# A change to a kernel

A Trainium2 kernel in raw Bass. Each change is traced through the code before it is run; then its result is given, and at the end why.

## The inputs

From the reference program:

~~~python
D_MODEL = 1024
BATCH = 1
SEQ = 128
DEPTH = 2
DEC_BATCH = 1
DEC_SEQ = 512
PAST_LEN = 128
GRID_W = 64
HEAD_DIM = 64
BRANCH_W = 256
N_BRANCH = 4
CHUNK = 128
GMLP_GROUPS = 4
CONV_W = 31
RWKV_HEADS = 4
N_DIR = 2
DECAY_LORA = 64
ICL_LORA = 64
GATE_LORA = 128
ATT_HEADS = 4
KV_HEADS = 2
Q_PER_KV = ATT_HEADS // KV_HEADS
WINDOW = 128
BLOCK = 128
ROPE_BASE = 10000.0
ATT_SCALE = HEAD_DIM ** -0.5
NEG_INF = -1e30
N_GROUPS = 4
EXPERTS_PER_GROUP = 4
N_EXPERTS = N_GROUPS * EXPERTS_PER_GROUP
TOP_K = 2
EXPERT_FF = 256
N_MOD = 6
RMS_EPS = 1e-6
LN_EPS = 1e-5
GN_EPS = 64e-5
SPLIT_SIZES = (BRANCH_W, BRANCH_W, BRANCH_W, BRANCH_W, BRANCH_W, BRANCH_W, BRANCH_W, N_DIR * DECAY_LORA, N_DIR * ICL_LORA, GATE_LORA, ATT_HEADS * HEAD_DIM, KV_HEADS * HEAD_DIM, KV_HEADS * HEAD_DIM)
IN_COLS = sum(SPLIT_SIZES)
kernel_name = 'hybrid_prefix_diffusion_step'
~~~

The reference program's inputs, by name, type and shape:

~~~text
x_prompt: float32 [1, 128, 1024]
x_sample: float32 [1, 512, 1024]
cache_k: float32 [1, 2, 128, 2, 64]
cache_v: float32 [1, 2, 128, 2, 64]
state_rwkv: float32 [1, 2, 2, 4, 64, 64]
c: float32 [1, 1024]
c_ctx: float32 [1024]
norm1_g: float32 [2, 1024]
norm2_g: float32 [2, 1024]
final_norm_g: float32 [1024]
w_mod: float32 [2, 1024, 6144]
b_mod: float32 [2, 6144]
w_in: float32 [2, 1024, 2688]
gmlp_ln_g: float32 [2, 256]
gmlp_ws: float32 [2, 4, 128, 128]
gmlp_bs: float32 [2, 4, 128]
conv_w: float32 [2, 31, 256]
conv_b: float32 [2, 256]
conv_ln_g: float32 [2, 256]
conv_ln_b: float32 [2, 256]
rwkv_w0: float32 [2, 2, 256]
rwkv_w2: float32 [2, 2, 64, 256]
rwkv_a0: float32 [2, 2, 256]
rwkv_a2: float32 [2, 2, 64, 256]
rwkv_g2: float32 [2, 128, 256]
rwkv_kk: float32 [2, 256]
rwkv_ka: float32 [2, 256]
rwkv_rk: float32 [2, 4, 64]
rwkv_lnx_g: float32 [2, 256]
rwkv_lnx_b: float32 [2, 256]
attn_sink: float32 [2, 4]
w_gate: float32 [2, 1024, 4096]
b_gate: float32 [2, 4096]
w_branch: float32 [2, 4, 256, 1024]
w_out: float32 [2, 1024, 1024]
w_rg: float32 [2, 1024, 4]
b_rg: float32 [2, 4]
w_re: float32 [2, 1024, 16]
b_re: float32 [2, 16]
w_e_gate: float32 [2, 16, 1024, 256]
w_e_up: float32 [2, 16, 1024, 256]
w_e_down: float32 [2, 16, 256, 1024]
~~~

## The kernel

This version passes the check below. Parts that the changes do not touch are left out, as marked.

~~~python
from contextlib import ExitStack
import numpy as np
import concourse.bass as bass
from concourse import mybir
F32 = mybir.dt.float32
F32R = mybir.dt.float32r
ALU = mybir.AluOpType
ACT = mybir.ActivationFunctionType
AX = mybir.AxisListType
P = 128
D = 1024
DEPTH = 2
KT = D // P
NB = 5
LAT = NB - 1
TOK = NB * P
W = 256
FT = W // P
HD = 64
# ... lines 20 to 24 left out
OUTS = LINE - 2 * PAD
LAT_OUT = P + PAD
EG = NE // 4
LEVELS = 7
SLOT = KT * 512
# ... lines 30 to 35 left out
SLOTS_MOD, SLOTS_IN, SLOTS_BEHIND, SLOTS_BACK, SLOTS_OUT = 4, 6, 16, KT, 2
AT_IN = SLOTS_MOD
AT_BEHIND = AT_IN + SLOTS_IN
AT_BACK = AT_BEHIND + SLOTS_BEHIND
AT_OUT = AT_BACK + SLOTS_BACK
SLOTS = AT_OUT + SLOTS_OUT
RING = 2
HALF = TOK // 2
PIECES = KT * 4 * 2
STAGES = 4
STEPS = [(0, 0), (1, 4), (2, 3), (3, 2), (4, 1)]
GMLP_PARTS, CONV_PARTS, LN_PARTS, ATT_PARTS, STEP_PARTS = 4, 22, 4, 5, 19
# ... lines 48 to 51 left out
ATT_AT = LN_AT + LN_PARTS
SCAN_AT = ATT_AT + NB * ATT_PARTS
# ... lines 54 to 60 left out
        bank = 6 + n % 2
# ... lines 62 to 74 left out
def closed(n):
    return n + (n < len(PARTS) and PARTS[n][2])
# ... lines 77 to 93 left out
def fields(sizes):
    at, out = 0, {}
    for name, n in sizes:
        out[name] = (at, n)
        at += n
    return out, at
# ... lines 100 to 102 left out
ROWS, NROWS = fields([("gmlp_g", W), ("conv_g", W), ("conv_lb", W), ("w0", 2 * W), ("a0", 2 * W), ("kkw", W), ("ka", W),
                      ("rk", W), ("lnx_g", W), ("lnx_b", W), ("sink", 4), ("br", 20)])
# ... lines 105 to 126 stand in the diff
    "gate_mm": 2 * PIECES, "sig_done": 2 * PIECES, "gates_kept": 16 * PIECES // STAGES,
# ... lines 128 to 131 left out
    **{name: TILES for name in ("tileT_mm", "tile_hi", "tile_split", "gu_half_mm", "gu_mm", "silu_done", "hid_done", "hidT_mm", "hidT_hi", "hidT_split")},
# ... lines 133 to 140 stand in the diff
}
# ... lines 142 to 144 left out
    def value(self, name, k):
        return self.layer * PER[name] + k + (1 if name == "x_done" else 0)
    def next(self, name, n=1):
        self.seen[name] = self.seen.get(name, 0) + n
        return self.value(name, self.seen[name])
# ... lines 150 to 153 left out
def build(nc, a):
    ctx = ExitStack()
    with ctx:
        def sb(name, cols, dt=F32):
            return ctx.enter_context(nc.sbuf_tensor(name, [P, cols], dt))
        def sem(name):
            return ctx.enter_context(nc.semaphore(name))
# ... lines 161 to 164 left out
        brT_mm = sem("brT_mm")
# ... lines 166 to 174 stand in the diff
        dve_chain = sem("dve_chain")
# ... lines 176 to 180 left out
        gb_done = sem("gb_done")
        gelu_done = sem("gelu_done")
        gk_done = sem("gk_done")
        glu_done = sem("glu_done")
        gmlp_mm = sem("gmlp_mm")
        gramB_mm = sem("gramB_mm")
        gramK_mm = sem("gramK_mm")
        hT_act = sem("hT_act")
        hT_dve = sem("hT_dve")
        hT_mm = sem("hT_mm")
        hid_done = sem("hid_done")
        hz_done = sem("hz_done")
# ... lines 193 to 197 left out
        mix_done = sem("mix_done")
# ... lines 199 to 206 stand in the diff
        modc_done = sem("modc_done")
        mrow_done = sem("mrow_done")
        mrow_mm = sem("mrow_mm")
        n_mm = sem("n_mm")
        nl_ready = sem("nl_ready")
        oA_done = sem("oA_done")
        oB_done = sem("oB_done")
# ... lines 214 to 216 left out
        pool_chain = sem("pool_chain")
# ... lines 218 to 221 left out
        qT_done = sem("qT_done")
        qkT_mm = sem("qkT_mm")
        rope_done = sem("rope_done")
# ... lines 225 to 228 left out
        sa_done = sem("sa_done")
        sa_mm = sem("sa_mm")
        scan_ready = sem("scan_ready")
# ... lines 232 to 243 left out
        step_done = sem("step_done")
        step_mm = sem("step_mm")
        t_done = sem("t_done")
        tc_done = sem("tc_done")
# ... lines 248 to 251 left out
        u_done = sem("u_done")
        u_mm = sem("u_mm")
# ... lines 254 to 260 left out
        wout_mm = sem("wout_mm")
# ... lines 262 to 269 stand in the diff
        y_mm = sem("y_mm")
# ... lines 271 to 278 stand in the diff
        tile_stored = [sem(f"tile{i}_stored") for i in range(2)]
# ... lines 280 to 305 left out
        Xt = sb("x", NB * D)
# ... lines 307 to 309 left out
        ring = sb("ring", RING * SLOT)
        arena_at = next_at()
        arena = sb("arena", 20480)
# ... lines 313 to 317 left out
        scanb = sb("scan_masks", NSCANB)
# ... lines 319 to 322 left out
        ps = ctx.enter_context(nc.psum_tensor("ps", [P, 4096], F32))
        x = Xt[:, :].rearrange("p (b d) -> p b d", b=NB)
        h = Ht[:, :].rearrange("p (k t) -> p k t", k=KT)
        def bank(b, n=512):
            return ps[:, b * 512:b * 512 + n]
# ... lines 328 to 336 left out
        ident = fixed("ident")
# ... lines 338 to 349 left out
        w_lo = split("w_lo", ring_at, RING * SLOT)[:, :]
        hz_hi = split("hz_hi", x_at, KT * TOK)[:, :].rearrange("p (k t) -> p k t", k=KT)
        hz_lo = split("hz_lo", arena_at + 4 * 13312, KT * TOK)[:, :].rearrange("p (k t) -> p k t", k=KT)
        wz_hi = [split("wz_hi0", mbc_at, SLOT // 2)[:, :], split("wz_hi1", arena_at + 4 * 18432, SLOT // 2)[:, :]]
        mix_hi = split("mix_hi", h_at, KT * TOK)[:, :].rearrange("p (k t) -> p k t", k=KT)
        mix_lo = split("mix_lo", arena_at + 4 * 8192, KT * TOK)[:, :].rearrange("p (k t) -> p k t", k=KT)
        wo_hi = [split("wo_hi0", rows_at, SLOT // 2)[:, :], split("wo_hi1", arena_at + 4 * 13440, SLOT // 2)[:, :]]
# ... lines 357 to 380 left out
        pT = arena[:, 2048:4096].rearrange("p (s h q) -> p s h q", s=4, h=4)
# ... lines 382 to 394 stand in the diff
        aa = arena[:, 12416:12416 + 512].rearrange("p (d c) -> p d c", d=2)
        kks = arena[:, 12928:12928 + 512].rearrange("p (d c) -> p d c", d=2)
        rt = mbc_t[:, 0:512].rearrange("p (d c) -> p d c", d=2)
# ... lines 398 to 405 stand in the diff
# ... lines 406 to 417 left out
        S = sb("scan_state", 256)[:, :].rearrange("p (g v) -> p g v", g=4)
        S0 = sb("scan_state_scaled", 256)[:, :].rearrange("p (g v) -> p g v", g=4)
# ... lines 420 to 444 left out
        def half_in(ap, v, first=AT_IN):
            at = (first + v // 2) % RING * SLOT + v % 2 * (SLOT // 2)
            return ap[:, at:at + SLOT // 2]
# ... lines 448 to 454 left out
        def over(ap, at, n):
            v = ap.unsqueeze(at)
            return v.broadcast_to([n if i == at else c for i, c in enumerate(v.shape)])
# ... lines 458 to 550 left out
        def _(pool):
            now = Place()
            pool.dma_start(Xt[:, :], a["x"]).then_inc(x_loaded, 16)
            with pool.Fori(0, DEPTH) as layer:
# ... lines 555 to 574 left out
                pool.sem_inc(waits_settled, 1)
# ... lines 576 to 578 left out
                pool.sem_inc(waits_settled, 1)
                nothing = a["stream"][DEPTH * (SLOTS - SLOTS_BACK):].rearrange("s p (r d) -> (s p r) d", d=D)
                for at in range(0, TILES * P, D):
                    n = min(D, TILES * P - at)
# ... lines 583 to 605 stand in the diff
# ... lines 606 to 609 left out
                pool.sem_inc(waits_settled, 1)
                wbranch = a["wbranch"][pick].rearrange("o p c -> (o p) c")
                pool.dma_start(arena[:, 0:1024], wbranch[:, 0:1024]).then_inc(wb0_loaded, 16)
# ... lines 613 to 637 left out
        def _(pe):
            now = Place()
            def mm(out, lhsT, rhs, start=True, stop=True):
                return nc.tensor.matmul(out, lhsT, rhs, start=start, stop=stop)
# ... lines 642 to 710 left out
            with pe.Fori(0, DEPTH) as layer:
# ... lines 712 to 722 left out
                pe.wait_ge(hz_done, now.next("hz_done"))
# ... lines 724 to 730 stand in the diff
                            if g >= 8 and half == 0:
# ... lines 732 to 753 left out
                pe.wait_ge(glu_done, now.next("glu_done"))
# ... lines 755 to 761 stand in the diff
                for b in range(NB):
# ... lines 763 to 769 stand in the diff
                branch_transposes(zab[:, :, 512:768])
                pe.wait_ge(rope_done, now.next("rope_done"))
                pe.wait_ge(brT_done, now.next("brT_done"))
                for g in range(3):
                    for b in range(NB):
                        src = zd[:, 0] if b == 0 else qkr[:, b]
# ... lines 776 to 821 left out
                for s, blocks in enumerate(STEPS):
# ... lines 823 to 843 left out
# ... lines 844 to 913 stand in the diff
                    ins = mm(ps[:, b * W:(b + 1) * W], lorT[:, 2, b * P:(b + 1) * P], col("g2"))
# ... lines 915 to 941 left out
# ... lines 942 to 948 stand in the diff
                            if g == 4 and half == 0:
# ... lines 950 to 1040 left out
        def _(act):
# ... lines 1042 to 1056 left out
            def h_scaled(b_at, rounded=None):
                for f in range(0, KT, 2):
# ... lines 1059 to 1066 left out
                    ins.then_inc(hT_act, 1)
                    act.wait_ge(hT_mm, now.next("hT_mm"))
            def round_in(v):
                j, u = v // 2, AT_IN + v // 2
                if v % 2 == 0:
# ... lines 1072 to 1078 stand in the diff
                    ins = nc.scalar.copy(brT[:, 2 * n + f, :], ps[:, 2048 + 1024 * f:2048 + 1024 * f + TOK])
                ins.then_inc(brT_done, 1)
            def mod_row_out(i, bk):
                act.wait_ge(mod_mm, now.value("mod_mm", i + 1))
                nc.scalar.copy(mod_row, bank(bk)[0:2, :]).then_inc(mod_rows, 1)
# ... lines 1084 to 1088 left out
            def behind_out(lo, hi):
                for what, i, part, bk in PARTS[lo:hi]:
                    if what == "rows" and part:
                        mod_row_out(i, bk)
                    elif what == "cols":
                        mod_column_out(i, bk)
                    elif what == "gate" and part:
                        f, n = i // 8, i % 8 // 2
                        act.wait_ge(gate_mm, now.value("gate_mm", 2 * (i + 1)))
                        if i >= STAGES:
                            act.wait_ge(gates_kept[i % STAGES], now.value("gates_kept", 16 * (i // STAGES)))
                        A(stage[:, i % STAGES], bank(bk, HALF), ACT.Sigmoid,
                          bias=col("bgate")[:, n * KT + f:n * KT + f + 1]).then_inc(sig_done, 2)
# ... lines 1102 to 1107 left out
            with act.Fori(0, DEPTH) as layer:
# ... lines 1109 to 1137 left out
                A(zl[:, :, 0:128], zl[:, :, 0:128], ACT.Tanh).then_inc(lora_done, 1)
# ... lines 1139 to 1145 stand in the diff
                    ins = nc.scalar.copy(cin[f][:, PAD + P + PAD:PAD + P + PAD + LAT * P], ps[:, 1024 * f + P:1024 * f + TOK])
                ins.then_inc(cin_done, 1)
                behind_out(closed(CONV_AT), closed(LN_AT))
                root(rstd)
                act.wait_ge(cln_done, now.next("cln_done"))
                A(zab[:, :, 512:768], zab[:, :, 512:768], ACT.Silu).then_inc(oB_done, 1)
# ... lines 1152 to 1172 left out
                for s, blocks in enumerate(STEPS):
                    part = SCAN_AT + s * STEP_PARTS
# ... lines 1175 to 1182 left out
                    A(at_.rearrange("p d c -> p (d c)"), bank(3), ACT.Exp)
# ... lines 1184 to 1203 stand in the diff
                def mod_rows_out(to):
                    act.wait_ge(mrow_mm, now.next("mrow_mm"))
                    nc.scalar.copy(to[:, 0, :], ps[:, 2048:3072])
                    nc.scalar.copy(to[:, 1, :], ps[:, 3072:4096]).then_inc(mrow_done, 1)
                def round_out(v):
                    u = AT_OUT + v // 2
                    if v % 2 == 0:
# ... lines 1211 to 1217 stand in the diff
                act.wait_ge(proj_mm, now.value("proj_mm", 4 * KT))
# ... lines 1219 to 1226 left out
                for b in range(NB):
                    act.wait_ge(rows_mm, now.next("rows_mm"))
                    at = 1024 + 1024 * (b % 3)
# ... lines 1230 to 1288 left out
        def _(dve):
# ... lines 1290 to 1303 left out
            def h_scaled(b_at, parts=None):
                for f in range(1, KT, 2):
# ... lines 1306 to 1311 left out
                    ins.then_inc(hT_dve, 1)
                    if parts:
                        dve.wait_ge(hT_dve, now.next("hT_dve"))
                        dve.wait_ge(hT_act, now.next("hT_act"))
                        two = slice(f - 1, f + 1)
                        ins = V.tensor_tensor(parts[1][:, two], h[:, two], parts[0][:, two].bitcast(F32), ALU.subtract)
# ... lines 1318 to 1325 stand in the diff
                dve.wait_ge(mod_scale_done, now.next("mod_scale_done"))
            def layer_stats(src):
# ... lines 1328 to 1331 left out
                dve.sem_inc(waits_settled, 1)
# ... lines 1333 to 1337 left out
# ... lines 1338 to 1348 stand in the diff
                V.tensor_reduce(best, vals, AX.X, ALU.max).then_inc(dve_chain, 1)
                dve.wait_ge(dve_chain, now.next("dve_chain"))
                V.tensor_tensor(t20, vals, over(best, 2, n), ALU.is_equal).then_inc(dve_chain, 1)
# ... lines 1352 to 1360 left out
            with dve.Fori(0, DEPTH) as layer:
# ... lines 1362 to 1399 left out
                for t in range(TAPS):
                    for f in range(FT):
                        src = cin[f][:, t:t + OUTS]
# ... lines 1403 to 1406 left out
                    if t < TAPS - 1:
# ... lines 1408 to 1414 stand in the diff
                                          rstd[:, b:b + 1], ALU.subtract, ALU.mult)
# ... lines 1416 to 1418 left out
                V.tensor_tensor(ob, ob, over(row("conv_g"), 1, NB), ALU.mult).then_inc(dve_chain, 1)
                dve.wait_ge(dve_chain, now.next("dve_chain"))
                V.tensor_tensor(ob, ob, over(row("conv_lb"), 1, NB), ALU.add).then_inc(cln_done, 1)
# ... lines 1422 to 1468 left out
                for s, blocks in enumerate(STEPS):
# ... lines 1470 to 1514 left out
                    V.tensor_tensor(kt_, kt_, bt, ALU.mult).then_inc(dve_chain, 1)
                    dve.wait_ge(dve_chain, now.next("dve_chain"))
                    V.tensor_tensor(bt, bt, aa, ALU.mult).then_inc(tilde_done, 1)
                    for d in range(2):
# ... lines 1519 to 1587 stand in the diff
# ... lines 1588 to 1652 left out
                def add_to_x(g):
# ... lines 1654 to 1656 left out
# ... lines 1657 to 1665 stand in the diff
# ... lines 1666 to 1806 left out
def shape_constants():
# ... lines 1808 to 1811 left out
    half = HD // 4
# ... lines 1813 to 1830 left out
    s_, t_ = t[:, None], t[None, :]
# ... lines 1832 to 1834 left out
        up, before = (s_ <= t_, s_ < t_) if d == 0 else (s_ >= t_, s_ > t_)
# ... lines 1836 to 1841 left out
    scanb = np.zeros((P, NSCANB), np.float32)
    for d in range(2):
# ... lines 1844 to 1859 stand in the diff
# ... lines 1860 to 1899 left out
    fix, scanf, scanb = shape_constants()
# ... lines 1901 to 1923 left out
~~~

## The check

Each version is built for the chip and then run in the instruction-level simulator with its race detector on. The run must end, and the outputs must be finite and agree with the reference within bounds. A version can fail by a data race, a semaphore race, a deadlock, NaN or inf, wrong values, a read of memory that it has not written, or a refusal by the build. The simulator fills memory that was never written with NaN and refuses most reads of bytes that still belong to an earlier tile. The race detector takes semaphore waits and drains, with what follows from them, as order. Queue order serves between TensorE's matmuls and transposes, except in the row-tile case below; on another engine it does not order a compute instruction's write after an earlier compute instruction's read, whatever the distance. It also counts as data races, when nothing orders them, two engines on one PSUM bank and 32-partition quadrant, reads included; two matmuls from different row tiles of one tiling mode into one bank and quadrant; and two Pool instructions in which different Q7 cores both read or both write the same 16 partitions, the cores being counted from each operand's start partition. A wait on an engine's compute instruction covers its earlier compute instructions. Most reads of SBUF or PSUM bytes last written under another tensor's name are refused, padding included.

## Change 1, to the kernel above

~~~diff
--- before.py
+++ after.py
@@ -105,22 +105,24 @@
 FIX, NFIX = fields([("ident", P), ("cos", LAT * HD), ("sin", LAT * HD), ("band", 3 * P), ("iota", 4), ("first_row", NE),
                     ("over_row", NE), ("over_tile", OVER), ("one", 1)])
 SCANF, NSCANF = fields([("incl", 2 * P), ("excl", 2 * P), ("halves", 2)])
-SCANB, NSCANB = fields([("gram", 4 * P), ("lev", (LEVELS - 1) * 2 * P), ("lev0", 4 * P)])
+INNER = LEVELS - 2
+SCANB, NSCANB = fields([("gram", 4 * P), ("lev", INNER * 2 * HD), ("lev0", 4 * HD), ("eye", HD)])
+NLS = 3
 PER = {
     **{name: 1 for name in (
         "pads_zeroed", "keys_ready", "scan_ready", "state_ready", "vn_done", "gmlp_mm", "oA_done",
-        "glu_done", "cin_mm", "cin_done", "cln_done", "conv_done", "convT_mm", "oB_done", "rope_done", "qkT_mm", "qT_done",
+        "glu_done", "cin_done", "cln_done", "conv_done", "oB_done", "rope_done", "qkT_mm", "qT_done",
         "lora_done", "lorT_mm", "lorT_done", "g_mm", "oC_done", "gelu_done", "bsig_done",
         "logits_read", "route_max", "route_exp", "chosen_done", "rank_mm", "slots_done", "over_done", "scale_rows_done")},
     "ssq_done": 1 + NB, "mod_scale_done": 2, "mrow_mm": 4, "mrow_done": 3,
-    "pool_chain": 2, "xn_done": 2 * NB, "hT_mm": KT, "hT_act": KT // 2, "hT_dve": KT // 2,
+    "conv_mm": 2, "pool_chain": 1, "xn_done": 2 * NB, "hT_mm": KT, "hT_act": KT // 2, "hT_dve": KT // 2,
     "brT_mm": 4, "brT_done": 4,
     **{name: NB for name in ("scores_mm", "smax_done", "probs_done", "probsT_mm", "probsT_done", "att_mm", "att_done")},
     **{name: len(STEPS) for name in (
         "wa_mm", "wa_pre", "wa_done", "decay_mm", "exp_done", "tilde_done", "s0_done", "tildeT_mm", "tildeT_act", "tildeT_dve",
-        "gramB_mm", "gramK_mm", "gb_done", "gk_done", "n_mm", "u_mm", "u_done", "sa_mm", "sa_done", "step_mm", "step_done")},
-    **{name: len(STEPS) * (LEVELS - 1) for name in ("nl_ready", "x_mm", "xm_done", "y_mm")},
-    "t_done": len(STEPS) * LEVELS, "xf_done": len(STEPS) * (LEVELS - 2), "tc_done": len(STEPS) * (LEVELS - 1),
+        "gramB_mm", "gramK_mm", "gb_done", "gk_done", "n_mm", "nc_done", "t_done", "u_mm", "u_done", "sa_mm", "sa_done", "step_mm", "step_done")},
+    **{name: len(STEPS) * (INNER + 1) for name in ("x_mm", "xm_done", "yt_mm", "tc_done")},
+    **{name: 2 * len(STEPS) * INNER for name in ("nl_ready", "y_mm", "ttc_done")},
     "var_ready": 5 + len(STEPS), "std_ready": 5 + len(STEPS),
     "slot_loaded": 16 * SLOTS // RING,
     **{name: MODS for name in ("mod_mm", "mod_rows", "modT_mm", "modc_done")},
@@ -133,8 +135,8 @@
     **{name: 3 * TILES for name in ("piece_hi", "piece_split")},
     **{name: 2 * TILES for name in ("down_mm", "down_out")},
     "rows_zeroed": 4 * 16, "rows_sent": 2 * NB * 16, "rows_back": 2 * 16, "first_scaled": NB,
-    "mixhi_done": KT, "mixlo_done": KT, "ohi_done": 2 * SLOTS_OUT, "olo_done": 2 * SLOTS_OUT,
-    "hz_done": 1, "zhi_done": 2 * SLOTS_IN, "zlo_done": 2 * SLOTS_IN,
+    "mixhi_done": KT, "mixlo_done": KT,
+    "hz_done": 1, "whi_done": 2 * (SLOTS_IN + SLOTS_OUT), "wlo_done": 2 * (SLOTS_IN + SLOTS_OUT),
     "x_done": NB,
     "params_loaded": 2 * 16, "x_kept": 16, "cache_out": 2 * 16, "state_stored": 16, "x_back": 16, "wb0_loaded": 16, "wb1_loaded": 16,
     "dve_chain": 241,
@@ -166,9 +168,7 @@
         bsig_done = sem("bsig_done")
         cache_out = sem("cache_out")
         cin_done = sem("cin_done")
-        cin_mm = sem("cin_mm")
         cln_done = sem("cln_done")
-        convT_mm = sem("convT_mm")
         conv_done = sem("conv_done")
         decay_mm = sem("decay_mm")
         down_mm = sem("down_mm")
@@ -199,8 +199,6 @@
         modT_mm = sem("modT_mm")
         mixhi_done = sem("mixhi_done")
         mixlo_done = sem("mixlo_done")
-        ohi_done = sem("ohi_done")
-        olo_done = sem("olo_done")
         mod_mm = sem("mod_mm")
         mod_rows = sem("mod_rows")
         mod_scale_done = sem("mod_scale_done")
@@ -262,8 +260,13 @@
         x_back = sem("x_back")
         x_done = sem("x_done")
         x_kept = sem("x_kept")
+        whi_done = sem("whi_done")
+        wlo_done = sem("wlo_done")
+        conv_mm = sem("conv_mm")
         x_mm = sem("x_mm")
-        xf_done = sem("xf_done")
+        yt_mm = sem("yt_mm")
+        ttc_done = sem("ttc_done")
+        nc_done = sem("nc_done")
         xm_done = sem("xm_done")
         xn_done = sem("xn_done")
         xo_done = sem("xo_done")
@@ -271,8 +274,6 @@
         z_act = sem("z_act")
         z_dve = sem("z_dve")
         z_mm = sem("z_mm")
-        zhi_done = sem("zhi_done")
-        zlo_done = sem("zlo_done")
         waits_settled = sem("waits_settled")
         piece_loaded = [sem(f"piece{i}_loaded") for i in range(RAW)]
         tile_loaded = [sem(f"tile{i}_loaded") for i in range(2)]
@@ -382,13 +383,15 @@
         ropet = mbc_t[:, 0:LAT * 384].rearrange("p (b c) -> p b c", b=LAT)
         gb = Xt[:, 0:2048].rearrange("p (g e t) -> p g e t", g=8, e=2)
         gk = Xt[:, 2048:4096].rearrange("p (g e t) -> p g e t", g=8, e=2)
-        nl = Xt[:, 4096:5120].rearrange("p (g t) -> p g t", g=8)
-        Tc = arena[:, 0:512].rearrange("p (g t) -> p g t", g=8)
-        Xc = arena[:, 512:1024].rearrange("p (g t) -> p g t", g=8)
-        TTc = arena[:, 19840:19840 + 512].rearrange("p (g t) -> p g t", g=8)
+        usa = Xt[:, 4096:5120].rearrange("p (e g v) -> p e g v", e=2, g=8)
+        ub, sa = usa[:, 0], usa[:, 1]
+        T2 = arena[:, 0:1024].rearrange("p (e g t) -> p e g t", e=2, g=8)
+        Tc, TTc = T2[:, 0], T2[:, 1]
         TT = arena[:, 1024:2048].rearrange("p (g t) -> p g t", g=8)
-        Xm = arena[:, 2048:3072].rearrange("p (g t) -> p g t", g=8)
-        ar = arena[:, 3072:5120].rearrange("p (g r e t) -> p g r e t", g=4, r=2, e=2)
+        Xc = arena[:, 2048:2560].rearrange("p (g t) -> p g t", g=8)
+        nb = arena[:, 2560:3072].rearrange("p (g t) -> p g t", g=8)
+        ar = arena[:, 3072:4096].rearrange("p (g e t) -> p g e t", g=4, e=2)
+        nl = [arena[:, at:at + 512].rearrange("p (g t) -> p g t", g=8) for at in (4096, 4608, 19840)]
         bT = arena[:, 10880:10880 + 512].rearrange("p (g t) -> p g t", g=4)
         kT = arena[:, 11392:11392 + 512].rearrange("p (g t) -> p g t", g=4)
         sw = arena[:, 11904:11904 + 512].rearrange("p (d c) -> p d c", d=2)
@@ -398,8 +401,6 @@
         at_ = mbc_t[:, 512:1024].rearrange("p (d c) -> p d c", d=2)
         bt = mbc_t[:, 1024:1536].rearrange("p (d c) -> p d c", d=2)
         kt_ = mbc_t[:, 1536:2048].rearrange("p (d c) -> p d c", d=2)
-        ub = nl[:, 0:4, :].rearrange("p a t -> p (a t)").rearrange("p (g v) -> p g v", g=8)
-        sa = nl[:, 4:8, :].rearrange("p a t -> p (a t)").rearrange("p (g v) -> p g v", g=8)
         y = brT[:, 4:6, :].rearrange("p k t -> p (k t)").rearrange("p (b c) -> p b c", b=NB)
         mrow = mbc_t[:, :].rearrange("p (g d) -> p g d", g=2)
         modc = modc_t[:, :].rearrange("p (j g) -> p j g", g=2)
@@ -583,23 +584,17 @@
                     pool.dma_start(rows_dram[at:at + n], nothing[0:n]).then_inc(rows_zeroed, 16)
                 pool.wait_ge(brT_done, now.next("brT_done", 3))
                 pool.sem_inc(waits_settled, 1)
-                nc.gpsimd.memset(Xm, 0.0).then_inc(pool_chain, 1)
-                pool.wait_ge(pool_chain, now.next("pool_chain"))
-                pool.sem_inc(waits_settled, 1)
-                nc.gpsimd.memset(ar[0:64, :, 1], 0.0)
-                nc.gpsimd.memset(ar[64:128, :, 0], 0.0).then_inc(scan_ready, 1)
+                nc.gpsimd.memset(TT, 0.0).then_inc(scan_ready, 1)
                 pool.wait_ge(constants_loaded, 3 * 16)
                 for s, blocks in enumerate(STEPS):
-                    pool.wait_ge(gb_done, now.next("gb_done"))
-                    for lev in range(LEVELS - 1):
-                        if lev:
-                            pool.wait_ge(x_mm, now.next("x_mm"))
-                        for d in range(2):
-                            o = SCANB["lev"][0] + (lev * 2 + d) * P
-                            ins = nc.gpsimd.tensor_tensor(nl[:, 4 * d:4 * d + 4], gb[:, 4 * d:4 * d + 4, 0, :],
-                                                          over(scanb[:, o:o + P], 1, 4), ALU.mult)
-                        ins.then_inc(nl_ready, 1)
-                    pool.wait_ge(x_mm, now.next("x_mm"))
+                    pool.wait_ge(nc_done, now.next("nc_done"))
+                    for lev in range(INNER):
+                        if lev >= NLS:
+                            pool.wait_ge(x_mm, now.value("x_mm", s * (INNER + 1) + lev - NLS + 1))
+                        o = SCANB["lev"][0] + lev * 2 * HD
+                        masks = scanb[:, o:o + 2 * HD].rearrange("p (d t) -> p d t", d=2)
+                        nc.gpsimd.tensor_tensor(nl[lev % NLS].rearrange("p (d h) t -> p d h t", d=2), nb.rearrange("p (d h) t -> p d h t", d=2),
+                                                over(masks, 2, 4), ALU.mult).then_inc(nl_ready, 2)
                     if s == 0:
                         pool.wait_ge(state_ready, now.next("state_ready"))
                         pool.sem_inc(waits_settled, 1)
@@ -724,7 +719,7 @@
                 for j in range(SLOTS_IN):
                     n = 512 if j < SLOTS_IN - 1 else P
                     for half in range(2):
-                        pe.wait_ge(zlo_done, now.next("zlo_done"))
+                        pe.wait_ge(wlo_done, now.next("wlo_done"))
                         w_parts = [t.rearrange("p (k c) -> p k c", k=4)[:, :, 0:n] for t in (wz_hi[half], half_in(w_lo, 2 * j + half))]
                         for b in range(NB):
                             g = j * NB + b
@@ -755,7 +750,7 @@
                 for f in range(FT):
                     for b in range(NB):
                         ins = transpose(ps[:, 1024 * f + b * P:1024 * f + (b + 1) * P], zab[:, b, 512 + f * P:512 + (f + 1) * P])
-                ins.then_inc(cin_mm, 1)
+                ins.then_inc(conv_mm, 1)
                 pe.wait_ge(brT_done, now.next("brT_done"))
                 behind(closed(CONV_AT), closed(LN_AT))
                 pe.wait_ge(conv_done, now.next("conv_done"))
@@ -763,7 +758,7 @@
                     at = 0 if b == 0 else LAT_OUT + (b - 1) * P
                     for f in range(FT):
                         ins = transpose(ps[:, b * W + f * P:b * W + (f + 1) * P], cacc[f][:, at:at + P])
-                ins.then_inc(convT_mm, 1)
+                ins.then_inc(conv_mm, 1)
                 behind(closed(LN_AT), closed(ATT_AT))
                 pe.wait_ge(oB_done, now.next("oB_done"))
                 banks_left(closed(ATT_AT))
@@ -844,70 +839,94 @@
                     behind(closed(part + 5), closed(part + 6))
                     pe.wait_ge(tildeT_act, now.next("tildeT_act"))
                     pe.wait_ge(tildeT_dve, now.next("tildeT_dve"))
+                    rows64 = (slice(0, 64), slice(64, P))
+                    for g in range(4):
+                        for r in rows64:
+                            for par, of in enumerate(rows64):
+                                mm(bank(4 + par)[r, g * HD:(g + 1) * HD], ar[of, g, 0, r], bT[of, g, r])
+                    for g in range(4):
+                        for r in rows64:
+                            for par, of in enumerate(rows64):
+                                ins = mm(bank(4 + par)[r, (4 + g) * HD:(5 + g) * HD], bT[of, g, r], ar[of, g, 0, r])
+                    ins.then_inc(n_mm, 1)
                     for half, src, made in ((0, bT, gramB_mm), (2048, kT, gramK_mm)):
                         if made is gramK_mm:
                             banks_left(closed(part + 6))
+                            pe.wait_ge(tc_done, now.value("tc_done", s * (INNER + 1) + 1))
+                            pe.wait_ge(nc_done, now.next("nc_done"))
                         for g in range(4):
-                            for par in range(2):
-                                o = half + (2 * g + par) * 256
-                                ins = mm(ps[:, o:o + 256].rearrange("p (e t) -> p e t", e=2), src[:, g], ar[:, g, par])
+                            for par, of in enumerate(rows64):
+                                o = half + par * 1024 + g * 256
+                                ins = mm(ps[:, o:o + 256].rearrange("p (e t) -> p e t", e=2), src[of, g], ar[of, g])
                         ins.then_inc(made, 1)
                     pe.wait_ge(gb_done, now.next("gb_done"))
-                    for g in range(4):
-                        for par in range(2):
-                            o = (2 * g + par) * P
-                            ins = mm(ps[:, o:o + P], ar[:, g, par, 0, :], bT[:, g])
-                    ins.then_inc(n_mm, 1)
                     pe.wait_ge(gk_done, now.next("gk_done"))
                     behind(closed(part + 6), part + 8)
-                    for lev in range(LEVELS - 1):
-                        pe.wait_ge(t_done, now.next("t_done"))
-                        pe.wait_ge(nl_ready, now.next("nl_ready"))
-                        for g in range(8):
-                            ins = mm(bank(0)[:, g * HD:(g + 1) * HD], nl[:, g], Tc[:, g])
+                    for lev in range(INNER + 1):
+                        pe.wait_ge(tc_done, now.next("tc_done"))
+                        if lev < INNER:
+                            pe.wait_ge(nl_ready, now.next("nl_ready", 2))
+                            for g in range(8):
+                                for r in rows64:
+                                    ins = mm(bank(0)[r, g * HD:(g + 1) * HD], nl[lev % NLS][r, g], Tc[r, g])
+                        else:
+                            for g in (0, 4, 1, 5, 2, 6, 3, 7):
+                                early, late = rows64 if g < 4 else rows64[::-1]
+                                ins = mm(bank(0)[late, g * HD:(g + 1) * HD], gb[early, g, 0, late], Tc[early, g])
                         ins.then_inc(x_mm, 1)
                         lo, mid, hi = level_parts(part, lev)
                         behind(lo, mid)
                         pe.wait_ge(xm_done, now.next("xm_done"))
-                        if lev < LEVELS - 2:
+                        if lev:
+                            pe.wait_ge(ttc_done, now.next("ttc_done", 2))
+                        if lev < INNER:
                             for g in range(8):
-                                mm(bank(2)[:, g * HD:(g + 1) * HD], TT[:, g], Xc[:, g])
-                            pe.wait_ge(xf_done, now.next("xf_done"))
-                            pe.wait_ge(tc_done, now.next("tc_done"))
+                                for r in rows64:
+                                    ins = mm(bank(2)[r, g * HD:(g + 1) * HD], TTc[r, g], Xc[r, g])
+                            ins.then_inc(y_mm, 2)
                             for g in range(8):
-                                ins = mm(bank(3)[:, g * HD:(g + 1) * HD], Xm[:, g], TTc[:, g])
+                                for r in rows64:
+                                    ins = mm(bank(3)[r, g * HD:(g + 1) * HD], Xc[r, g], TTc[r, g])
                         else:
-                            pe.wait_ge(tc_done, now.next("tc_done"))
-                            pe.sem_inc(waits_settled, 1)
-                            for g in range(8):
-                                early, late = (slice(0, 64), slice(64, P)) if g < 4 else (slice(64, P), slice(0, 64))
+                            for g in (0, 4, 1, 5, 2, 6, 3, 7):
+                                early, late = rows64 if g < 4 else rows64[::-1]
                                 ins = mm(bank(3)[early, g * HD:(g + 1) * HD], Xc[late, g], TTc[late, g])
-                        ins.then_inc(y_mm, 1)
+                        ins.then_inc(yt_mm, 1)
                         behind(mid, hi)
                     pe.wait_ge(t_done, now.next("t_done"))
                     pe.wait_ge(s0_done, now.next("s0_done"))
                     def v_of(g8):
                         hd = g8 % 4
                         return zc[:, blocks[g8 // 4], 512 + hd * HD:512 + (hd + 1) * HD]
+                    def by_row_half(at, g):
+                        return bank(at + g % 2)[:, g // 2 * HD:(g // 2 + 1) * HD]
                     for g in range(8):
-                        mm(bank(2)[:, g * HD:(g + 1) * HD], ar[:, g // 2, g % 2, 0, :], S0[:, g // 2], True, False)
-                        ins = mm(bank(2)[:, g * HD:(g + 1) * HD], gk[:, g, 0, :], v_of(g), False, True)
+                        of = rows64[g % 2]
+                        mm(by_row_half(2, g), ar[of, g // 2, 0, :], S0[of, g // 2], g < 2, False)
+                    for g in range(8):
+                        ins = mm(by_row_half(2, g), gk[:, g, 0, :], v_of(g), False, g >= 6)
                     ins.then_inc(u_mm, 1)
+                    for g in range(8):
+                        of = rows64[g % 2]
+                        mm(by_row_half(0, g), ar[of, g // 2, 1, :], S0[of, g // 2], g < 2, False)
+                    for g in range(8):
+                        mm(by_row_half(0, g), gk[:, g, 1, :], v_of(g), False, False)
                     pe.wait_ge(u_done, now.next("u_done"))
                     for g in range(8):
-                        ins = mm(bank(3)[:, g * HD:(g + 1) * HD], TT[:, g], ub[:, g])
+                        ins = mm(bank(2)[:, g * HD:(g + 1) * HD], TT[:, g], ub[:, g])
                     ins.then_inc(sa_mm, 1)
                     pe.wait_ge(sa_done, now.next("sa_done"))
                     for g in range(8):
-                        o = bank(0)[:, g * HD:(g + 1) * HD]
-                        mm(o, ar[:, g // 2, g % 2, 1, :], S0[:, g // 2], True, False)
-                        mm(o, gb[:, g, 1, :], sa[:, g], False, False)
-                        mm(o, gk[:, g, 1, :], v_of(g), False, True)
-                    for g in range(8):
-                        d, par, hd = g // 4, g % 2, g % 4
-                        o = ps[par * 64:(par + 1) * 64, 512 + (g // 2) * HD:512 + (g // 2 + 1) * HD]
-                        mm(o, bt[:, d, hd * HD:(hd + 1) * HD], sa[:, g], True, False)
-                        ins = mm(o, kt_[:, d, hd * HD:(hd + 1) * HD], v_of(g), False, True)
+                        mm(by_row_half(0, g), gb[:, g, 1, :], sa[:, g], False, g >= 6)
+                    for g in range(0, 8, 2):
+                        for way in range(2):
+                            for par in range(2):
+                                d, hd = g // 4, g % 4 + par
+                                o = bank(3)[rows64[par], g // 2 * HD:(g // 2 + 1) * HD]
+                                if way == 0:
+                                    mm(o, bt[:, d, hd * HD:(hd + 1) * HD], sa[:, g + par], True, False)
+                                else:
+                                    ins = mm(o, kt_[:, d, hd * HD:(hd + 1) * HD], v_of(g + par), False, True)
                     ins.then_inc(step_mm, 1)
                 pe.wait_ge(step_done, now.next("step_done", len(STEPS)))
                 for b in range(NB):
@@ -942,7 +961,7 @@
                 pe.wait_ge(mixlo_done, now.next("mixlo_done", KT))
                 for c in range(SLOTS_OUT):
                     for half in range(2):
-                        pe.wait_ge(olo_done, now.next("olo_done"))
+                        pe.wait_ge(wlo_done, now.next("wlo_done"))
                         w_parts = [t.rearrange("p (k c) -> p k c", k=4) for t in (wo_hi[half], half_in(w_lo, 2 * c + half, AT_OUT))]
                         for b in range(NB):
                             g = c * NB + b
@@ -1072,7 +1091,7 @@
                     act.wait_ge(slot_loaded[u % RING], now.load(u))
                 if v >= 2:
                     act.wait_ge(z_mm, now.value("z_mm", 2 * ((j - 1) * NB + (NB if v % 2 else 1))))
-                nc.scalar.copy(wz_hi[v % 2], half_in(ring, v)).then_inc(zhi_done, 1)
+                nc.scalar.copy(wz_hi[v % 2], half_in(ring, v)).then_inc(whi_done, 1)
             def branch_out(n):
                 act.wait_ge(brT_mm, now.next("brT_mm"))
                 for f in range(FT):
@@ -1139,7 +1158,7 @@
                 root(rstd)
                 behind_out(0, closed(CONV_AT))
                 branch_out(0)
-                act.wait_ge(cin_mm, now.next("cin_mm"))
+                act.wait_ge(conv_mm, now.next("conv_mm"))
                 act.wait_ge(pads_zeroed, now.next("pads_zeroed"))
                 for f in range(FT):
                     nc.scalar.copy(cin[f][:, PAD:PAD + P], ps[:, 1024 * f:1024 * f + P])
@@ -1184,20 +1203,23 @@
                     A(gm.rearrange("p g e -> p (g e)"), bank(4, 8), ACT.Exp).then_inc(exp_done, 1)
                     behind_out(part + WA_PARTS, closed(part + 5))
                     act.wait_ge(tildeT_mm, now.next("tildeT_mm"))
-                    for par in range(2):
-                        r = slice(64 * par, 64 * par + 64)
-                        nc.scalar.copy(ar[r, :, par, 0, :], bank(0)[r].rearrange("p (g t) -> p g t", g=4))
+                    nc.scalar.copy(ar[:, :, 0, :], bank(0).rearrange("p (g t) -> p g t", g=4))
                     nc.scalar.copy(bT, bank(2).rearrange("p (g t) -> p g t", g=4)).then_inc(tildeT_act, 1)
-                    behind_out(closed(part + 5), part + 8)
+                    behind_out(closed(part + 5), closed(part + 6))
+                    act.wait_ge(n_mm, now.next("n_mm"))
+                    nc.scalar.copy(nb.rearrange("p (g r) t -> p r g t", r=2),
+                                   ps[:, 2048:3072].rearrange("p (r e g t) -> p r e g t", r=2, e=2, g=4)[:, :, 1]).then_inc(nc_done, 1)
+                    behind_out(closed(part + 6), part + 8)
                     for lev in range(LEVELS - 1):
                         act.wait_ge(x_mm, now.next("x_mm"))
                         nc.scalar.copy(Xc.rearrange("p g t -> p (g t)"), bank(0)).then_inc(xm_done, 1)
                         lo, _, hi = level_parts(part, lev)
                         behind_out(lo, hi)
                     act.wait_ge(u_mm, now.next("u_mm"))
-                    nc.scalar.copy(ub.rearrange("p g v -> p (g v)"), bank(2)).then_inc(u_done, 1)
+                    nc.scalar.copy(ub.rearrange("p (g r) v -> p r g v", r=2),
+                                   ps[:, 1024:2048].rearrange("p (r g v) -> p r g v", r=2, g=8)[:, :, 0:4]).then_inc(u_done, 1)
                     act.wait_ge(sa_mm, now.next("sa_mm"))
-                    nc.scalar.mul(sa.rearrange("p g v -> p (g v)"), bank(3), -1.0).then_inc(sa_done, 1)
+                    nc.scalar.mul(sa.rearrange("p g v -> p (g v)"), bank(2), -1.0).then_inc(sa_done, 1)
                 root(gs2)
                 behind_out(closed(NORM_AT), len(PARTS))
                 branch_out(2)
@@ -1211,7 +1233,7 @@
                         act.wait_ge(slot_loaded[u % RING], now.load(u))
                     if v >= 2:
                         act.wait_ge(wout_mm, now.value("wout_mm", 1 if v == 2 else NB))
-                    nc.scalar.copy(wo_hi[v % 2], half_in(ring, v, AT_OUT)).then_inc(ohi_done, 1)
+                    nc.scalar.copy(wo_hi[v % 2], half_in(ring, v, AT_OUT)).then_inc(whi_done, 1)
                 for f in range(KT):
                     act.wait_ge(mix_done, now.value("mix_done", 4 * (f + 1)))
                     nc.scalar.copy(mix_hi[:, f], mixT[:, f]).then_inc(mixhi_done, 1)
@@ -1318,8 +1340,8 @@
                 if parts:
                     ins.then_inc(hz_done, 1)
             def rest_in(v):
-                dve.wait_ge(zhi_done, now.next("zhi_done"))
-                V.tensor_tensor(half_in(w_lo, v), half_in(ring, v), wz_hi[v % 2].bitcast(F32), ALU.subtract).then_inc(zlo_done, 1)
+                dve.wait_ge(whi_done, now.next("whi_done"))
+                V.tensor_tensor(half_in(w_lo, v), half_in(ring, v), wz_hi[v % 2].bitcast(F32), ALU.subtract).then_inc(wlo_done, 1)
             def mod_scale(s_at, norm):
                 V.scalar_tensor_tensor(A1, modc[:, s_at:s_at + KT, :], 1.0, over(col(norm), 2, 2),
                                                               ALU.add, ALU.mult).then_inc(mod_scale_done, 1)
@@ -1338,11 +1360,12 @@
                 V.tensor_scalar(rstd, var, LN_EPS, None, ALU.add).then_inc(var_ready, 1)
                 inverse_root(rstd)
             def masked_gram(dst, half):
-                for d in range(2):
-                    o = SCANB["gram"][0] + 2 * d * P
-                    ins = V.tensor_tensor(dst[:, 4 * d:4 * d + 4].rearrange("p g e t -> p g (e t)"),
-                                          ps[:, half + 1024 * d:half + 1024 * d + 1024].rearrange("p (g c) -> p g c", g=4),
-                                          over(scanb[:, o:o + 2 * P], 1, 4), ALU.mult)
+                o = SCANB["gram"][0]
+                masks = scanb[:, o:o + 4 * P].rearrange("p (d c) -> p d c", d=2)
+                for r in range(2):
+                    ins = V.tensor_tensor(dst.rearrange("p (d g r) e t -> p d g r (e t)", d=2, r=2)[:, :, :, r],
+                                          ps[:, half + 1024 * r:half + 1024 * r + 1024].rearrange("p (d g c) -> p d g c", d=2, g=2),
+                                          over(masks, 2, 2), ALU.mult)
                 return ins
             def first_max(vals, n, best, onehot):
                 iota = over(fixed("iota")[:, 0:n], 1, NB)
@@ -1408,7 +1431,7 @@
                         ins.then_inc(dve_chain, 1)
                         dve.wait_ge(dve_chain, now.next("dve_chain"))
                 ins.then_inc(conv_done, 1)
-                dve.wait_ge(convT_mm, now.next("convT_mm"))
+                dve.wait_ge(conv_mm, now.value("conv_mm", 2))
                 layer_stats(lambda b: ps[:, b * W:(b + 1) * W])
                 for b in range(NB):
                     ins = V.tensor_scalar(zab[:, b, 512:768], ps[:, b * W:(b + 1) * W], mv[:, 2 * b:2 * b + 1],
@@ -1519,69 +1542,54 @@
                         ins = V.tensor_tensor(S0[:, 2 * d:2 * d + 2], S[:, 2 * d:2 * d + 2], over(gm[:, 2 * d:2 * d + 2, d], 2, HD), ALU.mult)
                     ins.then_inc(s0_done, 1)
                     dve.wait_ge(tildeT_mm, now.next("tildeT_mm"))
-                    for par in range(2):
-                        r = slice(64 * par, 64 * par + 64)
-                        V.tensor_copy(ar[r, :, par, 1, :], bank(1)[r].rearrange("p (g t) -> p g t", g=4))
+                    V.tensor_copy(ar[:, :, 1, :], bank(1).rearrange("p (g t) -> p g t", g=4))
                     V.tensor_copy(kT, bank(3).rearrange("p (g t) -> p g t", g=4)).then_inc(tildeT_dve, 1)
+                    dve.wait_ge(n_mm, now.next("n_mm"))
+                    o, n = SCANB["lev0"]
+                    T16 = T2.rearrange("p e g t -> p (e g) t")
+                    for r in range(2):
+                        ins = V.tensor_tensor(T16.rearrange("p (d g r) t -> p d g r t", d=4, r=2)[:, :, :, r],
+                                              bank(4 + r).rearrange("p (d g t) -> p d g t", d=4, g=2),
+                                              over(scanb[:, o:o + n].rearrange("p (d t) -> p d t", d=4), 2, 2), ALU.mult)
+                    ins.then_inc(dve_chain, 1)
+                    dve.wait_ge(dve_chain, now.next("dve_chain"))
+                    o, n = SCANB["eye"]
+                    V.tensor_tensor(T16, T16, over(scanb[:, o:o + n], 1, 16), ALU.add).then_inc(tc_done, 1)
                     dve.wait_ge(gramB_mm, now.next("gramB_mm"))
                     masked_gram(gb, 0).then_inc(gb_done, 1)
                     dve.wait_ge(gramK_mm, now.next("gramK_mm"))
                     masked_gram(gk, 2048).then_inc(gk_done, 1)
-                    dve.wait_ge(gb_done, now.next("gb_done"))
-                    lv = SCANB["lev0"][0]
+                    dve.wait_ge(tc_done, now.value("tc_done", s * (INNER + 1) + 1))
+                    blocks64 = (slice(0, 64), slice(64, P))
+                    by_problem = [bank(i).rearrange("p (g t) -> p g t", g=8) for i in range(4)]
+                    for lev in range(INNER):
+                        dve.wait_ge(y_mm, now.next("y_mm", 2))
+                        V.tensor_tensor(Tc, Tc, by_problem[2], ALU.subtract).then_inc(tc_done, 1)
+                        dve.wait_ge(yt_mm, now.next("yt_mm"))
+                        V.tensor_tensor(TTc, TTc, by_problem[3], ALU.subtract).then_inc(ttc_done, 2)
+                        dve.wait_ge(tc_done, now.value("tc_done", s * (INNER + 1) + lev + 2))
+                        dve.wait_ge(ttc_done, now.next("ttc_done", 2))
+                    for r in blocks64:
+                        V.tensor_copy(TT[r, :, r], TTc[r])
+                    dve.wait_ge(yt_mm, now.next("yt_mm"))
                     for d in range(2):
-                        V.tensor_tensor(TT[:, 4 * d:4 * d + 4], gb[:, 4 * d:4 * d + 4, 0, :],
-                                        over(scanb[:, lv + (2 + d) * P:lv + (3 + d) * P], 1, 4), ALU.mult)
-                    dve.wait_ge(n_mm, now.next("n_mm"))
-                    blocks64 = (slice(0, 64), slice(64, P))
-                    for r in blocks64:
-                        for d in range(2):
-                            ins = V.tensor_tensor(Tc[r, 4 * d:4 * d + 4], bank(d)[r].rearrange("p (g t) -> p g t", g=4)[:, :, r],
-                                                  over(scanb[r, lv + d * P + r.start:lv + d * P + r.stop], 1, 4), ALU.mult)
-                    ins.then_inc(dve_chain, 1)
-                    dve.wait_ge(dve_chain, now.next("dve_chain"))
-                    V.tensor_tensor(TT, TT, over(ident, 1, 8), ALU.add)
-                    for r in blocks64:
-                        ins = V.tensor_tensor(Tc[r], Tc[r], over(ident[r, r], 1, 8), ALU.add)
+                        early, late = blocks64 if d == 0 else blocks64[::-1]
+                        ins = V.tensor_scalar(TT[early, 4 * d:4 * d + 4, late], by_problem[3][early, 4 * d:4 * d + 4],
+                                              -1.0, None, ALU.mult)
                     ins.then_inc(t_done, 1)
-                    dve.wait_ge(t_done, now.next("t_done"))
-                    for r in blocks64:
-                        ins = V.tensor_copy(TTc[r], TT[r, :, r])
-                    ins.then_inc(tc_done, 1)
-                    for lev in range(LEVELS - 1):
-                        by_problem = [bank(i).rearrange("p (g t) -> p g t", g=8) for i in range(4)]
-                        if lev < LEVELS - 2:
-                            dve.wait_ge(xm_done, now.value("xm_done", s * (LEVELS - 1) + lev + 1))
-                            for r in blocks64:
-                                ins = V.tensor_copy(Xm[r, :, r], Xc[r])
-                            ins.then_inc(xf_done, 1)
-                        dve.wait_ge(y_mm, now.next("y_mm"))
-                        dve.wait_ge(tc_done, now.next("tc_done"))
-                        if lev < LEVELS - 2:
-                            V.tensor_tensor(Tc, Tc, by_problem[2], ALU.subtract)
-                            for r in blocks64:
-                                ins = V.tensor_tensor(TT[r, :, r], TT[r, :, r], by_problem[3][r], ALU.subtract)
-                            ins.then_inc(t_done, 1)
-                            V.tensor_tensor(TTc, TTc, by_problem[3], ALU.subtract).then_inc(tc_done, 1)
-                        else:
-                            for d in range(2):
-                                early, late = blocks64 if d == 0 else blocks64[::-1]
-                                ins = V.tensor_scalar(TT[early, 4 * d:4 * d + 4, late], by_problem[3][early, 4 * d:4 * d + 4],
-                                                      -1.0, None, ALU.mult)
-                            ins.then_inc(t_done, 1)
-                        dve.wait_ge(t_done, now.next("t_done"))
                     dve.wait_ge(step_mm, now.next("step_mm"))
                     for d, blk in enumerate(blocks):
                         first = (s < 3) and not (s == 0 and d == 1)
                         if s == 0 and d == 1:
                             ins.then_inc(dve_chain, 1)
                             dve.wait_ge(dve_chain, now.next("dve_chain"))
-                        src = bank(0)[:, d * W:(d + 1) * W]
+                        src = ps[:, 0:1024].rearrange("p (r d g c) -> p d g r c", r=2, d=4, g=2)[:, d]
+                        to = y[:, blk].rearrange("p (g r c) -> p g r c", g=2, r=2)
                         if first:
-                            ins = V.tensor_copy(y[:, blk], src)
+                            ins = V.tensor_copy(to, src)
                         else:
-                            ins = V.tensor_tensor(y[:, blk], y[:, blk], src, ALU.add)
-                    V.tensor_tensor(S0, S0, bank(1, 256).rearrange("p (g v) -> p g v", g=4), ALU.add).then_inc(dve_chain, 1)
+                            ins = V.tensor_tensor(to, to, src, ALU.add)
+                    V.tensor_tensor(S0, S0, bank(3, 256).rearrange("p (g v) -> p g v", g=4), ALU.add).then_inc(dve_chain, 1)
                     dve.wait_ge(dve_chain, now.next("dve_chain"))
                     dst = state_out if s == 0 else S
                     for d in range(2):
@@ -1657,9 +1665,9 @@
                     dve.wait_ge(dve_chain, now.next("dve_chain"))
                     return V.tensor_tensor(xv, xv, acc, ALU.add)
                 def rest_out(v):
-                    dve.wait_ge(ohi_done, now.next("ohi_done"))
+                    dve.wait_ge(whi_done, now.next("whi_done"))
                     V.tensor_tensor(half_in(w_lo, v, AT_OUT), half_in(ring, v, AT_OUT), wo_hi[v % 2].bitcast(F32),
-                                    ALU.subtract).then_inc(olo_done, 1)
+                                    ALU.subtract).then_inc(wlo_done, 1)
                 dve.wait_ge(modc_done, now.next("modc_done", MODS - SLOTS_MOD))
                 mod_scale(4 * KT, "norm2")
                 rest_out(0)
@@ -1844,16 +1852,19 @@
         strict, incl = (s_ < t_, s_ <= t_) if d == 0 else (s_ > t_, s_ >= t_)
         o = SCANB["gram"][0] + 2 * d * P
         scanb[:, o:o + P], scanb[:, o + P:o + 2 * P] = strict, incl
-        for lev in range(LEVELS):
+        for lev in range(LEVELS - 1):
             m = 1 << lev
-            pair = (s_ // (2 * m) == t_ // (2 * m)) & (s_ // m != t_ // m) & strict
+            pair = ((s_ // (2 * m) == t_ // (2 * m)) & (s_ // m != t_ // m) & strict).astype(np.float32)
+            blocks = lambda v: np.concatenate([v[:64, :64], v[64:, 64:]])
             if lev:
-                o = SCANB["lev"][0] + ((lev - 1) * 2 + d) * P
-                scanb[:, o:o + P] = pair
+                o = SCANB["lev"][0] + ((lev - 1) * 2 + d) * HD
+                scanb[:, o:o + HD] = blocks(pair)
             else:
-                o = SCANB["lev0"][0] + d * P
-                scanb[:, o:o + P] = -pair.T.astype(np.float32)
-                scanb[:, o + 2 * P:o + 3 * P] = -pair.astype(np.float32)
+                o = SCANB["lev0"][0] + d * HD
+                scanb[:, o:o + HD] = -blocks(pair.T)
+                scanb[:, o + 2 * HD:o + 3 * HD] = -blocks(pair)
+    o = SCANB["eye"][0]
+    scanb[:, o:o + HD] = np.concatenate([np.eye(HD)] * 2)
     return fix, scanf, scanb
 def kernel(**inputs):
     import concourse.bacc as bacc
~~~

### Trace

1. Hunks in order.
 - Tables: `INNER = 5`, 64-wide `lev`, `lev0` and `eye` masks, `NLS = 3`, new `PER` counts. `zhi/zlo/ohi/olo` become `whi_done`/`wlo_done`, `cin_mm`/`convT_mm` become `conv_mm`, and `yt_mm`, `ttc_done`, `nc_done` are added.
 - Views: `usa` (ub, sa) in `Xt[:, 4096:5120]`; `T2` at arena 0, `TT` 1024, `Xc` 2048, `nb` 2560, `ar` 3072, `nl` at 4096, 4608 and 19840.
 - Pool: one memset of `TT`; `nl` built from `nb` in a ring of three.
 - PE: `n_mm` moves ahead of the grams into banks 4 and 5; grams split by row half; level products in 64-row tiles; u, sa, y and state products rearranged.
 - ACT: whole-tile copy into `ar`, new copy of banks 4/5 into `nb`, `ub` from banks 2/3, `sa` from bank 2.
 - DVE: `T2` built from banks 4/5, new `masked_gram`, new level loop, `y` from banks 0/1, state from bank 3.
 - Host: compact masks.

2. Counts per layer. `tc_done`: one from the `eye` add plus five from the loop is 6 per step, and `PER` says 5*6 = 30. `yt_mm`, `x_mm`, `xm_done`: 6 per step. `y_mm`: +2 for each of 5 levels, 50 in all; DVE uses `next("y_mm", 2)`. `ttc_done`: +2 five times; PE waits at levels 1 to 5 by 2. `nl_ready`: +2 at five levels. `conv_mm`: two increments; ACT waits for 1, DVE for value 2. `dve_chain` loses one link and gains one per step, so 241 stands. `whi_done` gets 12 + 4 = 16, matching `2 * (SLOTS_IN + SLOTS_OUT)`. All agree.

3. Does the level loop deadlock? Level 0: PE waits for `tc_done` 1 and `nl_ready` 2, issues x; ACT copies `Xc`; PE issues y and yt; DVE subtracts and raises `tc_done` to 2 and `ttc_done` to 2. Level 1 needs exactly these. Pool at level 3 waits for `x_mm` value 1, which is level 0, the last reader of `nl[0]`. At level 5 PE needs `tc_done` 6 and `ttc_done` 10, both supplied by the fifth trip. DVE copies `TTc` to `TT`, waits for `yt_mm` 6 and raises `t_done`. No cycle.

4. Row tiles. `n_mm` reads rows `of` and writes `bank(4 + par)`, so each row tile has its own bank. Grams: `half + par * 1024`, again separate banks. Level products at levels 0 to 4 take rows r into partitions r; the last takes early rows into late partitions for x and late rows into early partitions for yt, one row tile per output half. `by_row_half` sends odd and even g to different banks. Within each of these products, no two row tiles of one mode meet in one bank and quadrant.

5. Layout of N. The first `n_mm` loop puts `ar.T @ bT` in slot g of bank 4+par, the second puts `bT.T @ ar` in slot 4+g. `T16` index is `d*4 + g*2 + r` with source slot `d*2 + g`: d = 0,1 gives `Tc`, d = 2,3 gives `TTc`. The masks are `-pair.T` for d = 0,1 and `-pair` for 2,3. Consistent. `nb` takes e = 1, the untransposed N, which is what the old `nl` used.

6. PSUM accumulation in u and y. `g < 2` starts banks 2 and 3 (and 0 and 1) once each; later slots find clear bits and overwrite, then the `gk` products add. The Trainium skill's PSUM page describes this as the single `first_mm` idiom with disjoint columns. In bank 3 the state pairs start in different quadrants, and each pair finishes before the next start in its quadrants. Sound.

7. Who overwrites banks 4 and 5? gramK writes banks 4 to 7 after `tc_done` value `s * 6 + 1` and `nc_done`; both readers have left. Before `n_mm`, bank 4 held the `gm` source, read by ACT ahead of `tildeT_act`, and the previous step's gk was closed by `gk_done`. Writer against readers is closed.

8. The two readers against each other? ACT:
 `act.wait_ge(n_mm, now.next("n_mm"))`, then `nc.scalar.copy(nb..., ps[:, 2048:3072]...[:, :, 1])`: the upper half of bank 4 and of bank 5, all 128 partitions.
 DVE: `dve.wait_ge(n_mm, now.next("n_mm"))`, then for r in 0, 1 `V.tensor_tensor(..., bank(4 + r)..., ALU.mult)`: all of bank 4, then all of bank 5, all partitions.
 Both are released by the same increment at s = 0. Before its read ACT last printed wait is `tildeT_mm`, with only `behind_out` in between, whose printed waits are on `mod_mm`, `gate_mm` and `gates_kept`. DVE's own earlier wait is `tildeT_mm`. ACT raises `nc_done` after its copy, but only PE and Pool wait for it. DVE raises `dve_chain` and `tc_done` after its read, and ACT waits for neither before its copy.

9. Could another chain order them? DVE's read needs only `n_mm`, which depends on `tildeT_act` and `tildeT_dve`, both earlier than either read. PE's joint wait on `tc_done` and `nc_done` comes after both. So the pair stays unordered at every step. The skill's PSUM page says ScalarE-read with VectorE-read on one bank and quadrant collides, whether bytes are shared or not, and the check counts reads too. The neighbouring code avoids this: after `tildeT_mm` ACT takes banks 0 and 2, DVE 1 and 3. This place does not.

10. Other places, briefly. After `u_mm`, ACT alone reads banks 2/3 while PE writes banks 0/1. `sa` goes to bank 2 after `u_done`, and the state to bank 3 after `sa_done`. `Tc` in bank 2 and `TTc` in bank 3 are DVE reads while ACT reads bank 0. In level 1, x rewrites bank 0 after `xm_done`, through PE's earlier wait. `masked_gram` of `gb` reads banks 0 to 3 alone. `TT` zeros come from Pool's `scan_ready`; its DVE wait lies in left-out lines. Operands have at most three free dims, and Pool touches SBUF only.

11. Forecast: deadlock, values and build show no fault in the printed lines. The first fault met is the unordered ACT and DVE reads of banks 4 and 5 after `n_mm` in the first scan step, a PSUM bank conflict the detector should report.

Verdict before the run: it fails with a data race (chance of passing: 7 in 100).

### Result

The version failed with a data race.

~~~text
PsumBankConflict: PSUM bank conflict (core 0): Activation READ(ps) and the earlier DVE READ(ps) both use PSUM bank 4, partitions 0-31, and nothing orders them: the earlier instruction is DVE instruction #249 and engine Activation is only synchronized with DVE instructions through #248.
Prior Instruction I-11232 : DVE TensorTensor wait:S[n_mm]>=R[DVE_tmp_11004] out=[dt.float32@arena_set:[[20480, 128], [128, 8], [1, 64]]] in=[dt.float32@ps_set+2048:[[4096, 128], [1, 512]], dt.float32@scan_masks_set+1152:[[1472, 128], [64, 4], [0, 2], [1, 64]]] op=AluOpType.mult 
Current Instruction I-9173 : ACT TensorCopy wait:S[n_mm]>=R[Activation_tmp_8681] out=[dt.float32@arena_set+2560:[[20480, 128], [64, 2], [128, 4], [1, 64]]] in=[dt.float32@ps_set+2304:[[4096, 128], [512, 2], [1, 256]]]  update:S[nc_done]++1
~~~

## Trying a fix

Step 8 already found this. Activation's I-9173, the `nb` copy, starts at column 2304, inside bank 4. DVE's I-11232, instruction #249, reads bank 4 from column 2048. Activation is synchronized with DVE only through #248. Bank 5 is exposed likewise. One `nc_done` wait before DVE's two reads orders both banks.

~~~diff
--- before.py
+++ after.py
@@ -1546,4 +1546,5 @@
                     V.tensor_copy(kT, bank(3).rearrange("p (g t) -> p g t", g=4)).then_inc(tildeT_dve, 1)
                     dve.wait_ge(n_mm, now.next("n_mm"))
+                    dve.wait_ge(nc_done, now.next("nc_done"))
                     o, n = SCANB["lev0"]
                     T16 = T2.rearrange("p e g t -> p (e g) t")
~~~

Activation raises `nc_done` once per step on the copy itself, so DVE reads banks 4 and 5 only after that copy has ended. No count changes. The copy needs only `n_mm` and the background parts, neither of which waits for this DVE read in the printed lines, so no cycle appears. The remaining risk is a later fault that the first one hid, such as bank 3 now holding the state product when the next step's left-out lines begin. Chance of passing: 80 in 100.

The patched version passed the check.

The run confirms that one `nc_done` wait on DVE is enough for the check, and that neither a deadlock nor a second fault lay behind this one; it was not run on a chip. The patch cures the fault: DVE's reads follow ACT's copy. It gives up the overlap of that copy with DVE's reads, and DVE now also waits for what ACT runs before the copy, the `behind_out(closed(part + 5), closed(part + 6))` parts included. The kept `n_mm` wait is implied by `nc_done`, so it adds no order. The printed lines show no other place to mend.

## Why change 1 failed

The case turns on the check's rule that two engines on one PSUM bank and quadrant need an order, reads included. Before the change DVE was the one reader behind `n_mm`: Pool built `nl` from `gb` in SBUF, so ACT had no copy to make there.

A chip is exposed too: the Trainium skill's page "PSUM — Partial Sum Buffer" measures ScalarE-read against VectorE-read on one bank and quadrant as `PSUM_COLLISION`, status 1004, with mostly wrong data read, even on disjoint columns. Harm needs the reads to overlap in time, which the shared release by `n_mm` makes likely. Not run on a chip.

The trace in hindsight. The forecast was right; steps 8 and 9 decided it and hold. Step 8's list of `behind_out` waits rests partly on a guess, because the body of `mod_column_out` is left out; the message shows that nothing there ordered ACT after DVE's read. Step 10 left the wait for `scan_ready` open, its DVE line being left out; the patched version passed without touching it, so the check finds no fault there. Step 11's "first scan step" is not named by the message, though it follows from the same code serving every step. The trace named no second fault, and none showed.

To carry over. When a change gives two engines a read of the same PSUM bank and quadrant after one shared producer semaphore, check that waits, directly or through another engine, place one read after the other's completion: disjoint columns and read-only access do not remove the bank and quadrant conflict.
